# A change to a kernel

A Trainium2 kernel in Tile. Each change is traced through the code before it is run; then its result is given, and at the end why.

## The inputs

From the reference program:

~~~python
D_MODEL = 1024
BATCH = 1
SEQ = 1024
DEPTH = 2
DEC_BATCH = 8
DEC_SEQ = 8
PAST_LEN = 4096
PAGE_SIZE = 128
HEAD_DIM = 64
W_A = D_MODEL // 2
N_Q_HEADS = W_A // HEAD_DIM
N_KV_HEADS = 2
Q_PER_KV = N_Q_HEADS // N_KV_HEADS
W_KV = N_KV_HEADS * HEAD_DIM
WINDOW = 128
ROT_DIM = HEAD_DIM // 4
ROPE_THETA = 500000.0
MASK_VALUE = -1e30
CHUNK = 128
W_B = D_MODEL // 2
N_SG_GROUPS = 8
SG_GROUP_DIM = W_B // N_SG_GROUPS
W_C = D_MODEL // 2
HGRN_HEADS = 4
HGRN_DK = W_C // HGRN_HEADS
HGRN_CHUNK = 64
IN_SIZES = (W_A, W_KV, W_KV, W_A, W_B, W_B, W_B, W_C, W_C, W_C, W_C, D_MODEL, D_MODEL, D_MODEL)
IN_WIDTH = 2 * W_A + 2 * W_KV + 3 * W_B + 4 * W_C + 3 * D_MODEL
EPS = 1e-6
kernel_name = 'hybrid_swa_gmlp_hgrn2_step'
_drawn_inputs = setup_inputs
def setup_inputs(seed: int = 0) -> dict:
    key = jax.random.key(seed)
    ks = jax.random.split(key, 24)
    def nrm(k, shape, scale=1.0):
        return scale * jax.random.normal(k, shape, jnp.float32)
    return {
        'x_prompt': nrm(ks[0], (BATCH, SEQ, D_MODEL)),
        'x_sample': nrm(ks[1], (DEC_BATCH, DEC_SEQ, D_MODEL)),
        'cache_win_k': nrm(ks[2], (DEPTH, DEC_BATCH, WINDOW, N_KV_HEADS, HEAD_DIM)),
        'cache_win_v': nrm(ks[3], (DEPTH, DEC_BATCH, WINDOW, N_KV_HEADS, HEAD_DIM)),
        'state_hgrn': nrm(ks[4], (DEPTH, DEC_BATCH, HGRN_HEADS, HGRN_DK, HGRN_DK), 0.5),
        'c_prompt': nrm(ks[5], (BATCH, D_MODEL)),
        'c_sample': nrm(ks[6], (DEC_BATCH, D_MODEL)),
        'norm_g': 1.0 + nrm(ks[7], (DEPTH, D_MODEL), 0.05),
        'w_ada': nrm(ks[8], (DEPTH, D_MODEL, 3 * D_MODEL), D_MODEL ** -0.5),
        'b_ada': nrm(ks[9], (DEPTH, 3 * D_MODEL), 0.02),
        'w_in': nrm(ks[10], (DEPTH, D_MODEL, IN_WIDTH), D_MODEL ** -0.5),
        'q_norm_g': 1.0 + nrm(ks[11], (DEPTH, HEAD_DIM), 0.05),
        'k_norm_g': 1.0 + nrm(ks[12], (DEPTH, HEAD_DIM), 0.05),
        'sinks': nrm(ks[13], (DEPTH, N_Q_HEADS), 0.5),
        'sg_norm_g': 1.0 + nrm(ks[14], (DEPTH, W_B), 0.05),
        'w_spatial': nrm(ks[15], (DEPTH, N_SG_GROUPS, CHUNK, CHUNK), CHUNK ** -0.5),
        'b_spatial': 1.0 + nrm(ks[16], (DEPTH, N_SG_GROUPS, CHUNK), 0.02),
        'hgrn_lb': nrm(ks[17], (DEPTH, W_C)),
        'hgrn_norm_g': 1.0 + nrm(ks[18], (DEPTH, HGRN_DK), 0.05),
        'w_br_a': nrm(ks[19], (DEPTH, W_A, D_MODEL), W_A ** -0.5),
        'w_br_b': nrm(ks[20], (DEPTH, W_B, D_MODEL), W_B ** -0.5),
        'w_br_c': nrm(ks[21], (DEPTH, W_C, D_MODEL), W_C ** -0.5),
        'w_out': nrm(ks[22], (DEPTH, D_MODEL, D_MODEL), D_MODEL ** -0.5),
    }
def setup_inputs(seed=0):
    import zlib
    import numpy as np
    out = dict(_drawn_inputs(seed))
    spreads = {}
    factors = {'q_norm_g': 22.261, 'sinks': 47.445, 'b_spatial': 5.354, 'hgrn_norm_g': 3.147}
    for name, (base, spread) in spreads.items():
        noise = np.random.default_rng([zlib.crc32(name.encode()), seed]).standard_normal(out[name].shape)
        drawn = base * np.exp(spread * noise) if base else spread * noise
        out[name] = __import__('jax').numpy.asarray(drawn.astype(out[name].dtype))
    for name, factor in factors.items():
        out[name] = (out[name] * factor).astype(out[name].dtype)
    return out
~~~

## The kernel

This version passes the check below. Parts that the changes do not touch are left out, as marked.

~~~python
import math
import numpy as np
import concourse.bacc as bacc
import concourse.bass as bass
import concourse.tile as tile
from concourse import mybir
from concourse.bass_utils import run_bass_kernel_spmd
F32 = mybir.dt.float32
F32R = mybir.dt.float32r
I32 = mybir.dt.int32
U8 = mybir.dt.uint8
AF = mybir.ActivationFunctionType
ALU = mybir.AluOpType
AX = mybir.AxisListType
D = 1024
SEQ = 1024
NB = 8
TS = 8
NTOK = SEQ + NB * TS
EPS = 1e-6
NEG = -1e30
TINY = float(np.finfo(np.float32).tiny)
CH = [(0, 384), (384, 384), (768, 320)]
TT = [(i * 128, 128) for i in range(8)] + [(1024, 64)]
LEV = [1, 2, 4, 8, 16, 32, 64]
MLEV = [1, 2, 4, 8, 16]
def _columns():
    q, k, v, ga, ub, vb, gb, qc, fc, ic, gc, ma, mb, mc = np.cumsum(
        [0, 512, 128, 128, 512, 512, 512, 512, 512, 512, 512, 512, 1024, 1024])
# ... lines 30 to 51 stand in the diff
    c["mask_p"] = np.concatenate([prev, cur], 1).astype(f)
    ms = np.full((128, 2, 192), NEG, f)
# ... lines 54 to 77 left out
def _layout(x):
    f = np.float32
    a = {k: np.asarray(v) for k, v in x.items()}
    L = a["w_in"].shape[0]
    o = {}
    xt = np.concatenate([a["x_prompt"][0], a["x_sample"].reshape(NB * TS, D)], 0)
    o["xT"] = xt.T.reshape(8, 128, NTOK)
# ... lines 85 to 94 stand in the diff
    o["norm_g"] = a["norm_g"].reshape(L, 8, 128).transpose(0, 2, 1)
    o["qkg"] = np.broadcast_to(np.stack([a["q_norm_g"], a["k_norm_g"]], 1)[:, None], (L, 128, 2, 64))
    o["sink_p"] = np.broadcast_to(a["sinks"][:, None], (L, 128, 8))
# ... lines 98 to 115 left out
    for k, v in _consts().items():
        o["c_" + k] = np.ascontiguousarray(v)
    return o, L
# ... lines 119 to 130 stand in the diff
    dp = tc.alloc_tile_pool(name="dram", bufs=1, space=bass.MemoryType.DRAM)
    V, S, G, T = nc.vector, nc.scalar, nc.gpsimd, nc.tensor
    cnt = [0]
    def uid(s):
        cnt[0] += 1
        return f"{s}_{cnt[0]}"
    def slab(n="s", dt=F32):
        return sp.tile([128, 1152], dt, tag="slab", name=uid(n))
    def small(n, w, dt=F32, bufs=2):
        return sm.tile([128, w], dt, tag=n, name=uid(n), bufs=bufs)
    def bank(n="ps"):
        return px.tile([128, 512], F32, tag="aux", name=uid(n))
    def mbank():
        return pm.tile([128, 512], F32, tag="mm", name=uid("mm"))
    def v3(ap, b):
        return ap.rearrange("p (a b) -> p a b", b=b)
    def bc_in(ap, n):
        s = list(ap.shape)
        return ap.unsqueeze(len(s)).to_broadcast(s + [n])
    def bc_mid(ap, n):
        s = list(ap.shape)
        return ap.unsqueeze(1).to_broadcast([s[0], n] + s[1:])
    def cst(name, shape, dt=F32):
        t = cp.tile(shape, dt, tag="c_" + name, name="c_" + name)
# ... lines 155 to 165 stand in the diff
    V.tensor_mul(cT[:, :, 0:9], ctr, cts)
    mask_p = cst("mask_p", [128, 256])
    mask_h = cp.tile([128, len(MLEV), 64], U8, tag="mask_h", name="mask_h")
    mh = slab("mh")
    nc.sync.dma_start(v3(mh[:, 0:len(MLEV) * 64], 64), i["c_mask_h"])
# ... lines 171 to 187 stand in the diff
            V.scalar_tensor_tensor(y, a[:, :w], 1.5, y, ALU.add, ALU.mult)
    lbt = cp.tile([128, L, 4], F32, tag="lbt", name="lbt")
    oml = cp.tile([128, L, 4], F32, tag="oml", name="oml")
    def lower_bounds():
        raw = sm.tile([128, L, 4], F32, tag="lbr", name="lbr", bufs=1)
# ... lines 193 to 203 left out
        V.tensor_mul(raw, raw, bc_mid(mx, L))
        V.tensor_copy(lbt[:, 0], raw[:, 0])
        for l in range(1, L):
# ... lines 207 to 235 stand in the diff
        b = cp.tile([128, 24], F32, tag=f"bada{l}", name=f"bada{l}")
        nc.sync.dma_start(b, i["b_ada"][l])
        bada.append(b)
# ... lines 239 to 241 left out
    side = []
    def pump(n=1):
        for _ in range(n):
            for g in list(side):
                try:
                    next(g)
                except StopIteration:
                    side.remove(g)
    def drain(*gens):
        for g in gens:
            if g in side:
                side.remove(g)
            for _ in g:
                pass
    def prep(parts):
# ... lines 257 to 266 stand in the diff
        for m in range(0, MT_G, 2):
            units.append([(i["w_in"][l, m], 8, 0), (i["w_in"][l, m + 1], 8, 128)])
# ... lines 269 to 278 stand in the diff
            nxt[0] += 1
    def unit():
        w = ready.pop(0)
        return w
    class Main:
        first = False
# ... lines 285 to 289 left out
    M = Main()
    def f_mtile(w, off, kk, rhs, evac, npump=1):
        wh, wl = w
        for c, (t0, n) in enumerate(CH):
            ps = mbank()
            for k in range(kk):
                rh, rl = rhs(c, k)
                a, b = wh[:, k, off:off + 128], wl[:, k, off:off + 128]
                T.matmul(ps[:, 0:n], a, rh, start=k == 0, stop=False)
                T.matmul(ps[:, 0:n], b, rh, start=False, stop=False)
# ... lines 300 to 383 stand in the diff
        pss = bank("lvs")
        tot8 = None
        for a, m in enumerate(LEV):
# ... lines 387 to 432 left out
        for u0 in (0, 4, 8):
# ... lines 434 to 443 left out
        for u0 in (0, 4):
# ... lines 445 to 448 left out
            for u in range(u0, u0 + 4):
# ... lines 450 to 452 left out
                else:
                    V.scalar_tensor_tensor(SA[:, u * 128:u * 128 + 128], SA[:, u * 128 - 128:u * 128],
# ... lines 455 to 461 stand in the diff
        og = slab("og")
        G.memset(og[64:128, 1024:1152], 0.0)
        junk = small("hj", 128, bufs=1)
        for u0 in (0, 4):
            po = bank("po")
            for u in range(u0, u0 + 4):
                d = po[:, (u - u0) * 128:(u - u0) * 128 + 128]
                if u > 0:
                    T.matmul(d, Q[:, u * 128:u * 128 + 128], SA[:, u * 128 - 128:u * 128], start=True, stop=False)
                T.matmul(d, A[:, u * 128:u * 128 + 128], v[:, u * 128:u * 128 + 128], start=u == 0, stop=True)
            for u in range(u0, u0 + 4):
# ... lines 473 to 478 stand in the diff
        T.matmul(po[0:64, 0:128], A[0:64, 1024:1088], v[0:64, 1024:1152], start=False, stop=True)
        S.activation(junk[0:64], po[0:64, 0:128], AF.Square, accum_out=ss[0:64, 8:9])
        V.tensor_mul(og[0:64, 1024:1152], po[0:64, 0:128], gcs[0:64, 1024:1152])
# ... lines 482 to 491 left out
        vv = small("hv", 9)
        V.tensor_scalar(vv, ss, 1.0 / 128, EPS, ALU.mult, ALU.add)
        rs = small("hr", 9)
# ... lines 495 to 498 left out
        for u0 in (0, 4, 8):
# ... lines 500 to 504 left out
            else:
                T.transpose(pk[:, 0:64], og[0:64, 1024:1152], ident[0:64, 0:64])
# ... lines 507 to 534 stand in the diff
        V.tensor_max(mx[:, 0:n], mx[:, 0:n], sink)
# ... lines 536 to 543 left out
        V.reciprocal(rsum[:, 0:n], rsum[:, 0:n])
# ... lines 545 to 551 stand in the diff
        nc.gpsimd.dma_start(o["wvp"][l], v[:, 896:1024])
        nc.gpsimd.dma_start(o["wvs"][l, :, 120:128, :], v[0:64, 1024:1152])
        nc.gpsimd.dma_start(o["wvs"][l, :, 0:120, :], i["cv"][l, :, 8:128, :])
        KS = [[slab("ks", F32R) for _ in range(2)] for _ in range(2)]
        for n0 in (0, 4):
# ... lines 557 to 560 left out
            for a in range(2):
                p = pk[64 * a:64 * a + 64, :]
                hi, lo = KS[a]
# ... lines 564 to 568 left out
        kn = small("kn", 64, bufs=1)
        pk = bank("pkn")
# ... lines 571 to 583 stand in the diff
                S.copy(QS[0:64, a * 512:a * 512 + 512], p)
# ... lines 585 to 587 left out
            k0 = (n - 1) * 128 if n else 0
# ... lines 589 to 609 left out
            for a in range(2):
                for hb in range(nh):
                    pt = bank("pt")
# ... lines 613 to 632 left out
                                    yst[:, 0:1024].rearrange("p (g t) -> p g t", g=4))
# ... lines 634 to 640 stand in the diff
        ck, cv = slab("ck"), slab("cv")
# ... lines 642 to 666 left out
        pt, pn = bank("pts"), bank("ptn")
# ... lines 668 to 689 left out
    def vb_norm(l, VB, ss):
        V.tensor_add(ss[:, 0:9], ss[:, 0:9], ss[:, 9:18])
        V.tensor_scalar(ss[:, 0:9], ss[:, 0:9], 1.0 / 512, EPS, ALU.mult, ALU.add)
        rs = small("brs", 9)
        rsqrt(ss[:, 0:9], rs, 9)
        yield
        for j in range(4):
            for t, (t0, r) in enumerate(TT):
                d = VB[j][0:r, t * 128:t * 128 + 128]
                V.scalar_tensor_tensor(d, d, rs[0:r, t:t + 1], sgg[l][0:r, j * 128:j * 128 + 128], ALU.mult, ALU.mult)
            nc.gpsimd.dma_start(o["sgv"][l, :, j * 128:j * 128 + 128], VB[j][0:64, 1024:1152])
            yield
    def b_consts(l):
        a, b = slab("ws"), slab("ws2")
        ws[l], wss[l], sgg[l] = v3(a[:, 0:1024], 128), v3(b[0:64, 0:512], 64), b[:, 512:1024]
# ... lines 705 to 710 stand in the diff
        for g in gs:
            j, hf = g // 2, (g % 2) * 64
            pz = bank("pz")
            vv = v3(VB[j], 128)[:, :, hf:hf + 64]
# ... lines 715 to 734 left out
    qkg, qg8, sinkp, sinks, sgg, ws, wss, bsp, bsps = ({} for _ in range(9))
    def layer_consts(l):
        def ld(d, name, shape, src):
            t = cp.tile(shape, F32, tag=name, name=uid(name))
            nc.sync.dma_start(t, src)
            d[l] = t
        ld(qkg, "qkg", [128, 2, 64], i["qkg"][l])
        ld(sinkp, "sink_p", [128, 8], i["sink_p"][l])
        ld(sinks, "sink_s", [128, 4], i["sink_s"][l])
        ld(bsp, "bs", [128, 8], i["bs"][l])
        ld(bsps, "bs_s", [64, 8], i["bs_s"][l])
        t = cp.tile([128, 64], F32, tag="qg8", name=uid("qg8"))
        V.tensor_scalar_mul(t, qkg[l][:, 0, :], 0.125)
        qg8[l] = t
# ... lines 749 to 777 stand in the diff
                S.activation(f[:, t0:t0 + n], ps, AF.Sigmoid)
            def ev_q(c, t0, n, ps):
# ... lines 780 to 824 stand in the diff
        for u2 in range(2):
            s = [slab("vb"), slab("vb")]
            VB += s
            def ev_vb(t, r, ps):
                S.copy(s[0][0:r, t * 128:t * 128 + 128], ps[:, 0:128])
# ... lines 830 to 843 stand in the diff
            def ev_gb(t, r, ps):
                sg = small("gs", 256)
                S.activation(sg[0:r], ps, AF.Sigmoid)
                V.tensor_mul(sg[0:r], sg[0:r], ps)
# ... lines 848 to 854 stand in the diff
            yh, yl = [], []
            def load_y(src, gate):
                for kk in range(4):
                    y = slab("yr")
                    nc.sync.dma_start(y[:, 0:NTOK], src[kk])
                    if gate is not None:
                        g = slab("gr")
                        nc.sync.dma_start(g[:, 0:NTOK], gate[kk])
                        G.tensor_mul(y[:, 0:NTOK], y[:, 0:NTOK], g[:, 0:NTOK])
                    a, c = slab("yh", F32R), slab("yl", F32R)
                    split(a[:, 0:NTOK], c[:, 0:NTOK], y[:, 0:NTOK])
# ... lines 866 to 872 stand in the diff
            rhs_y = lambda c, k: (yh[k][:, CH[c][0]:CH[c][0] + CH[c][1]], yl[k][:, CH[c][0]:CH[c][0] + CH[c][1]])
            for j in range(8):
                w = unit()
                M.first = True
                sg = slab("sg")
                def ev_s(c, t0, n, ps):
                    S.activation(sg[:, t0:t0 + n], ps, AF.Sigmoid)
                f_mtile(w, 0, 8, rhs_h, ev_s)
                if j == 0:
                    drain(ly)
# ... lines 883 to 891 left out
        drain(*side)
        Hm = new_H()
# ... lines 894 to 926 stand in the diff
        p.release()
MANUAL = False
def kernel(**inputs):
    arrays, L = _layout(inputs)
    outs = _outputs(L)
    nc = bacc.Bacc("TRN2", target_bir_lowering=False, num_devices=1)
    ins = {k: nc.dram_tensor("in_" + k, a.shape, mybir.dt.from_np(a.dtype), kind="ExternalInput").ap()
           for k, a in arrays.items()}
    ous = {k: nc.dram_tensor("out_" + k, s, F32, kind="ExternalOutput").ap() for k, s in outs.items()}
    with tile.TileContext(nc) as tc:
        if MANUAL:
            with tc.manual_schedule():
                build(tc, ins, ous, L)
        else:
            build(tc, ins, ous, L)
    r = run_bass_kernel_spmd(nc, [{"in_" + k: a for k, a in arrays.items()}], core_ids=[0])
    r = {k: np.asarray(r.results[0]["out_" + k]) for k in outs}
    y = r["yT"].reshape(D, NTOK).T
    yp = np.ascontiguousarray(y[:SEQ]).reshape(1, SEQ, D)
    ys = np.ascontiguousarray(y[SEQ:]).reshape(NB, TS, D)
# ... lines 947 to 949 left out
~~~

## The check

Each version is built for the chip and then run in the instruction-level simulator with its race detector on. The run must end, and the outputs must be finite and agree with the reference within bounds. A version can fail by a data race, a semaphore race, a deadlock, NaN or inf, wrong values, a read of memory that it has not written, or a refusal by the build. The simulator fills memory that was never written with NaN and refuses most reads of bytes that still belong to an earlier tile. Tile gives a tile its slot at its first write; tiles of one tag take their slots in the order in which the code first writes them, while other ready work may be reordered; a deadlock over slots is found when the kernel is built.

## Change 1, to the kernel above

~~~diff
--- before.py
+++ after.py
@@ -30,22 +30,23 @@
     r = np.arange(128)
     pair = lambda o, g: np.concatenate([o + g * 64 + np.arange(64), o + (4 + g) * 64 + np.arange(64)])
     t = []
-    for h in range(4):
-        t += [fc + h * 128 + r, qc + h * 128 + r, ic + h * 128 + r, gc + h * 128 + r]
     t += [pair(ga, g) for g in range(4)]
     t += [k + r, v + r]
     t += [pair(q, g) for g in range(4)]
+    for h in range(4):
+        t += [fc + h * 128 + r, qc + h * 128 + r, ic + h * 128 + r, gc + h * 128 + r]
     for o in (vb, ub, gb):
         t += [o + j * 128 + r for j in range(4)]
-    for o in (mc, ma, mb):
+    for o in (ma, mc, mb):
         t += [o + j * 128 + r for j in range(8)]
     return t
 COLS = _columns()
-MT_C, MT_GA, MT_KV, MT_Q, MT_VB, MT_UB, MT_GB, MT_G = 0, 16, 20, 22, 26, 30, 34, 38
+MT_GA, MT_KV, MT_Q, MT_C, MT_VB, MT_UB, MT_GB, MT_G = 0, 4, 6, 10, 26, 30, 34, 38
 def _consts():
     f = np.float32
     c = {}
     c["ident"] = np.eye(128, dtype=f)
+    c["sel"] = np.ascontiguousarray(np.tile(np.eye(32, dtype=f), (4, 1))[:, :10])
     i = np.arange(128)
     cur = np.where(i[None, :] <= i[:, None], f(0), f(NEG))
     prev = np.where(i[None, :] > i[:, None], f(0), f(NEG))
@@ -85,10 +86,10 @@
     w = a["w_in"][:, :, np.concatenate(COLS)].reshape(L, 8, 128, len(COLS), 128)
     o["w_in"] = w.transpose(0, 3, 2, 1, 4)
     perm = np.concatenate(COLS[MT_GA:MT_GA + 4]) - COLS[MT_GA][0]
-    wb = np.stack([a["w_br_c"], a["w_br_a"][:, perm], a["w_br_b"]], 1)
+    wb = np.stack([a["w_br_a"][:, perm], a["w_br_c"], a["w_br_b"]], 1)
     o["w_br"] = wb.reshape(L, 3, 4, 128, 8, 128).transpose(0, 1, 4, 3, 2, 5)
     o["w_out"] = a["w_out"].reshape(L, 8, 128, 8, 128).transpose(0, 3, 2, 1, 4)
-    o["w_ada"] = a["w_ada"].reshape(L, 8, 128, 3, 1024).transpose(0, 3, 1, 2, 4)
+    o["w_ada"] = a["w_ada"].reshape(L, 8, 128, 24, 128).transpose(0, 3, 2, 1, 4)
     c = np.concatenate([a["c_prompt"], a["c_sample"]], 0)
     o["cT"] = c.T.reshape(8, 128, 9).transpose(1, 0, 2)
     o["b_ada"] = a["b_ada"].reshape(L, 24, 128).transpose(0, 2, 1)
@@ -119,12 +120,13 @@
 def _outputs(L):
     return dict(yT=(8, 128, NTOK), wkp=(L, 128, 128), wvp=(L, 128, 128), hp=(L, 4, 128, 128),
                 wks=(L, NB, 128, 128), wvs=(L, NB, 128, 128), hs=(L, NB, 4, 128, 128), sgv=(L, 64, 512))
+NSLAB = 17
 def build(tc, i, o, L):
     nc = tc.nc
     cp = tc.alloc_tile_pool(name="const", bufs=1)
     hp = tc.alloc_tile_pool(name="h", bufs=1)
     wp = tc.alloc_tile_pool(name="w", bufs=2)
-    sp = tc.alloc_tile_pool(name="slab", bufs=18)
+    sp = tc.alloc_tile_pool(name="slab", bufs=NSLAB)
     sm = tc.alloc_tile_pool(name="small", bufs=2)
     pm = tc.alloc_tile_pool(name="pmm", bufs=4, space=bass.MemoryType.PSUM)
     px = tc.alloc_tile_pool(name="paux", bufs=4, space=bass.MemoryType.PSUM)
@@ -155,11 +157,12 @@
         nc.sync.dma_start(t, i["c_" + name])
         return t
     ident = cst("ident", [128, 128])
+    sel = cst("sel", [128, 10])
     ones = cp.tile([128, 128], F32, tag="ones", name="ones")
     V.memset(ones, 1.0)
     cT = cp.tile([128, 8, 32], F32, tag="cT", name="cT")
-    ctr = sm.tile([128, 8, 9], F32, tag="ctr", name="ctr", bufs=1)
-    cts = sm.tile([128, 8, 9], F32, tag="cts", name="cts", bufs=1)
+    ctr = v3(slab("ctr")[:, 0:72], 9)
+    cts = v3(slab("cts")[:, 0:72], 9)
     nc.sync.dma_start(ctr, i["cT"])
     G.memset(cT, 0.0)
     S.activation(cts, ctr, AF.Sigmoid)
@@ -171,17 +174,13 @@
     V.tensor_copy(mask_h, v3(mh[:, 0:len(MLEV) * 64], 64))
     cos = cst("cos", [128, 9, 8])
     sin = cst("sin", [128, 9, 8])
-    tril = cst("tril", [128, 128])
-    trilb = cst("trilb", [64, 64])
     blk = cst("blk", [64, 8])
-    qb_s = cp.tile([128, 8, 64], F32, tag="qb_s", name="qb_s")
-    G.memset(qb_s, 0.0)
     def rsqrt(v, out, w):
-        y = out
-        it = small("rs_i", w, I32)
+        y, r = out, out.shape[0]
+        it = small("rs_i", 18, I32)[0:r]
         V.tensor_scalar(it[:, :w], v.bitcast(I32), 1, None, ALU.arith_shift_right)
         V.tensor_scalar(y.bitcast(I32), it[:, :w], -1, 0x5F3759DF, ALU.mult, ALU.add)
-        a = small("rs_a", w)
+        a = small("rs_a", 18)[0:r]
         for _ in range(3):
             V.tensor_mul(a[:, :w], y, y)
             V.scalar_tensor_tensor(a[:, :w], a[:, :w], -0.5, v, ALU.mult, ALU.mult)
@@ -207,29 +206,32 @@
             V.tensor_add(lbt[:, l], lbt[:, l - 1], raw[:, l])
         V.tensor_sub(lbt, lbt, bc_mid(raw[:, 0], L))
         V.tensor_scalar(oml, lbt, -1.0, 1.0, ALU.mult, ALU.add)
-    def ada(l, adaT, adaA, rounds):
-        for r in rounds:
+    def ada(l, kts):
+        adaT = ada_t[l]
+        for p in range(0, len(kts), 2):
             ps = bank("ada")
-            for k in range(8):
+            for a in range(2):
                 wa = slab("wa")
-                nc.sync.dma_start(wa[:, 0:1024], i["w_ada"][l, r, k])
-                for c in range(4):
-                    T.matmul(ps[32 * c:32 * c + 32, 0:256], cT[:, k, :], wa[:, c * 256:c * 256 + 256],
-                             start=k == 0, stop=k == 7, tile_position=(0, 32 * c))
-                yield
+                nc.sync.dma_start(v3(wa[:, 0:1024], 128), i["w_ada"][l, kts[p + a]])
+                for e in range(2):
+                    for c in range(4):
+                        k = 2 * c + e
+                        T.matmul(ps[32 * c:32 * c + 32, a * 128:a * 128 + 128], cT[:, k, :],
+                                 wa[:, k * 128:k * 128 + 128], start=e == 0, stop=e == 1, tile_position=(0, 32 * c))
             sb = slab("adas")
             S.copy(sb[:, 0:256], ps[:, 0:256])
             yield
             pt = bank("adat")
-            for hf in range(2):
-                T.transpose(pt[:, hf * 128:hf * 128 + 128], sb[:, hf * 128:hf * 128 + 128], ident)
-            av = adaT[:, r * 8:r * 8 + 8, :].rearrange("p (c h) n -> p c h n", h=2)
-            bv = bada[l][:, r * 8:r * 8 + 8].rearrange("p (c h) -> p c h", h=2)
-            for hf in range(2):
-                V.tensor_add(av[:, :, hf, :], v3(pt[:, hf * 128:hf * 128 + 128], 32)[:, :, 0:9],
-                             bc_in(bv[:, :, hf], 9))
-            if r == 1:
-                V.scalar_tensor_tensor(adaA, adaT[:, 8:16, :], 1.0, bc_in(gnorm[l][:, :], 9), ALU.add, ALU.mult)
+            for a in range(2):
+                T.matmul(pt[:, a * 16:a * 16 + 10], sb[:, a * 128:a * 128 + 128], sel, start=True, stop=True)
+            for a in range(2):
+                kt = kts[p + a]
+                d, b = adaT[:, kt, :], bada[l][:, kt:kt + 1]
+                if 8 <= kt < 16:
+                    V.tensor_scalar(d, pt[:, a * 16:a * 16 + 9], b, 1.0, ALU.add, ALU.add)
+                    V.tensor_scalar_mul(d, d, gnorm[l][:, kt - 8:kt - 7])
+                else:
+                    V.tensor_scalar_add(d, pt[:, a * 16:a * 16 + 9], b)
             yield
     bada, gnorm = [], []
     for l in range(L):
@@ -257,10 +259,12 @@
         wh = wp.tile([128, 8, 256], F32R, tag="wh", name=uid("wh"))
         wl = wp.tile([128, 8, 256], F32R, tag="wl", name=uid("wl"))
         for ap, kk, off in parts:
-            raw = wp.tile([128, 8, 128], F32, tag="wr", name=uid("wr"), bufs=2)
-            nc.sync.dma_start(raw[:, 0:kk], ap)
-            S.copy(wh[:, 0:kk, off:off + 128], raw[:, 0:kk])
-            V.tensor_sub(wl[:, 0:kk, off:off + 128], raw[:, 0:kk], wh[:, 0:kk, off:off + 128].bitcast(F32))
+            for k0 in range(0, kk, 4):
+                raw = wp.tile([128, 4, 128], F32, tag="wr", name=uid("wr"), bufs=3)
+                nc.sync.dma_start(raw, ap[:, k0:k0 + 4])
+                hi = wh[:, k0:k0 + 4, off:off + 128]
+                S.copy(hi, raw)
+                V.tensor_sub(wl[:, k0:k0 + 4, off:off + 128], raw, hi.bitcast(F32))
         return wh, wl
     units = []
     for l in range(L):
@@ -269,10 +273,11 @@
         for b in range(3):
             for j in range(8):
                 units.append([(i["w_in"][l, MT_G + 8 * b + j], 8, 0), (i["w_br"][l, b, j], 4, 128)])
-        for j in range(0, 8, 2):
+        for j in range(0, 4, 2):
             units.append([(i["w_out"][l, j], 8, 0), (i["w_out"][l, j + 1], 8, 128)])
     ready = []
     nxt = [0]
+    NPC = 2
     def prefetch():
         if nxt[0] < len(units):
             ready.append(prep(units[nxt[0]]))
@@ -300,84 +305,102 @@
                 T.matmul(ps[:, 0:n], a, rl, start=False, stop=k == kk - 1)
             evac(c, t0, n, ps[:, 0:n])
             M.group_end(npump)
-    def t_unit(H, evac, npump=1):
+    def t_unit(H, Hs, evac, npump=1):
         wh, wl = unit()
         M.first = True
         for t, (t0, r) in enumerate(TT):
             c, off = t // 3, (t % 3) * 128
             ps = mbank()
-            for k in range(8):
-                a, b = H[c][:, 0, k, off:off + r], H[c][:, 1, k, off:off + r]
-                T.matmul(ps[0:r, 0:256], a, wh[:, k, :], start=k == 0, stop=False)
-                T.matmul(ps[0:r, 0:256], a, wl[:, k, :], start=False, stop=False)
-                T.matmul(ps[0:r, 0:256], b, wh[:, k, :], start=False, stop=k == 7)
-            evac(t, r, ps[0:r, 0:256])
+            if r == 128:
+                for k in range(8):
+                    a, b = H[c][:, 0, k, off:off + r], H[c][:, 1, k, off:off + r]
+                    T.matmul(ps[:, 0:256], a, wh[:, k, :], start=k == 0, stop=False)
+                    T.matmul(ps[:, 0:256], a, wl[:, k, :], start=False, stop=False)
+                    T.matmul(ps[:, 0:256], b, wh[:, k, :], start=False, stop=k == 7)
+                evac(t, r, ps[:, 0:256])
+            else:
+                for k in range(8):
+                    a = Hs[:, k, :]
+                    T.matmul(ps[:, 0:256], a, wh[:, k, :], start=k == 0, stop=False)
+                    T.matmul(ps[:, 0:256], a, wl[:, k, :], start=False, stop=k == 7)
+                tm = small("tp", 256, bufs=1)
+                S.copy(tm[0:64], ps[64:128, 0:256])
+                V.tensor_add(tm[0:64], tm[0:64], ps[0:64, 0:256])
+                evac(t, r, tm[0:64])
             M.group_end(npump)
+    def sample_h(H2):
+        hs = hp.tile([128, 8, 128], F32R, tag="Hs", name=uid("Hs"))
+        S.copy(hs[:, :, 0:64], H2[:, 0, :, 256:320].bitcast(F32))
+        S.copy(hs[:, :, 64:128], H2[:, 1, :, 256:320].bitcast(F32))
+        return hs
     def split(dst_h, dst_l, src):
         S.copy(dst_h, src)
         V.tensor_sub(dst_l, src, dst_h.bitcast(F32))
     def new_H():
         return [hp.tile([128, 2, 8, n], F32R, tag=f"H{c}", name=uid("H")) for c, (t0, n) in enumerate(CH)]
-    def pre_norm(X, ssq, adaT, adaA):
+    def chunk(n="u"):
+        return small(n, 384)
+    def rstd_bc(c, ssq):
+        t0, n = CH[c]
+        tl = [(a, min(128, n - a)) for a in range(0, n, 128)]
         ps = bank("ss")
-        for t, (t0, r) in enumerate(TT):
-            T.matmul(ps[0:r, t:t + 1], ssq[:, t0:t0 + r], ones[:, 0:1], start=True, stop=True)
-        vv = small("nv", 9)
-        V.memset(vv[:, 8:9], 1.0)
-        V.tensor_scalar(vv[:, 0:8], ps[:, 0:8], 1.0 / D, EPS, ALU.mult, ALU.add)
-        V.tensor_scalar(vv[0:64, 8:9], ps[0:64, 8:9], 1.0 / D, EPS, ALU.mult, ALU.add)
-        rs = small("nr", 9)
-        rsqrt(vv, rs, 9)
-        dg = slab("dg")
-        for t, (t0, r) in enumerate(TT):
-            V.tensor_scalar_mul(dg[0:r, t0:t0 + r], ident[0:r, 0:r], rs[0:r, t:t + 1])
-        H = new_H()
-        for c, (t0, n) in enumerate(CH):
-            pb = bank("rb")
-            if c < 2:
-                T.matmul(pb[:, 0:n], ones, dg[:, t0:t0 + n], start=True, stop=True)
-            else:
-                T.matmul(pb[:, 0:256], ones, dg[:, t0:t0 + 256], start=True, stop=True)
-                T.matmul(pb[:, 256:320], ones[0:64, :], dg[0:64, 1024:1088], start=True, stop=True)
-            npr = min(n, SEQ - t0)
-            for k in range(8):
-                u = slab("nu")
-                V.tensor_mul(u[:, 0:n], X[k][:, t0:t0 + n], pb[:, 0:n])
-                V.tensor_scalar(u[:, 0:npr], u[:, 0:npr], adaA[:, k, 0:1], adaT[:, k, 0:1], ALU.mult, ALU.add)
-                if npr < n:
-                    us = v3(u[:, npr:n], TS)
-                    V.tensor_mul(us, us, bc_in(adaA[:, k, 1:9], TS))
-                    V.tensor_add(us, us, bc_in(adaT[:, k, 1:9], TS))
-                split(H[c][:, 0, k, :], H[c][:, 1, k, :], u[:, 0:n])
-        return H
-    def sumsq(X, k, ssq):
-        if k == 0:
-            S.activation(ssq[:, 0:NTOK], X[:, 0:NTOK], AF.Square)
-        else:
-            q = slab("sq")
-            S.activation(q[:, 0:NTOK], X[:, 0:NTOK], AF.Square)
-            V.tensor_add(ssq[:, 0:NTOK], ssq[:, 0:NTOK], q[:, 0:NTOK])
+        for t, (a, r) in enumerate(tl):
+            T.matmul(ps[0:r, t:t + 1], ssq[:, a:a + r], ones[:, 0:1], start=True, stop=True)
+        vv = small("nv", 3)
+        V.memset(vv, 1.0)
+        nf = n // 128
+        V.tensor_scalar(vv[:, 0:nf], ps[:, 0:nf], 1.0 / D, EPS, ALU.mult, ALU.add)
+        if nf < 3:
+            V.tensor_scalar(vv[0:64, 2:3], ps[0:64, 2:3], 1.0 / D, EPS, ALU.mult, ALU.add)
+        rs = small("nr", 3)
+        rsqrt(vv, rs, 3)
+        dg = chunk()
+        for t, (a, r) in enumerate(tl):
+            V.tensor_scalar_mul(dg[0:r, a:a + r], ident[0:r, 0:r], rs[0:r, t:t + 1])
+        pb = bank("rb")
+        nn = nf * 128
+        T.matmul(pb[:, 0:nn], ones, dg[:, 0:nn], start=True, stop=True)
+        if nn < n:
+            T.matmul(pb[:, nn:n], ones[0:64, :], dg[0:64, nn:n], start=True, stop=True)
+        return pb
+    def modulate(l, k, u, t0, n):
+        npr = max(0, min(n, SEQ - t0))
+        adaT = ada_t[l]
+        if npr:
+            V.tensor_scalar(u[:, 0:npr], u[:, 0:npr], adaT[:, 8 + k, 0:1], adaT[:, k, 0:1], ALU.mult, ALU.add)
+        if npr < n:
+            us = v3(u[:, npr:n], TS)
+            V.tensor_mul(us, us, bc_in(adaT[:, 8 + k, 1:9], TS))
+            V.tensor_add(us, us, bc_in(adaT[:, k, 1:9], TS))
+    def norm_chunk(l, c, X, ssq, Hc):
+        t0, n = CH[c]
+        pb = rstd_bc(c, ssq)
+        yield
+        for k in range(8):
+            u = chunk()
+            V.tensor_mul(u[:, 0:n], X[k][:, t0:t0 + n], pb[:, 0:n])
+            modulate(l, k, u, t0, n)
+            split(Hc[:, 0, k, :], Hc[:, 1, k, :], u[:, 0:n])
+            if k % 2:
+                yield
     def hgrn(l, h, f, q, v, gcs, spill):
         V.tensor_scalar(f[:, 0:NTOK], f[:, 0:NTOK], oml[:, l, h:h + 1], lbt[:, l, h:h + 1], ALU.mult, ALU.add)
         V.tensor_scalar_max(f[:, 0:NTOK], f[:, 0:NTOK], TINY)
         K = slab("hk")
         V.tensor_scalar(K[:, 0:NTOK], f[:, 0:NTOK], -1.0, 1.0, ALU.mult, ALU.add)
-        e = slab("he")
+        Q = slab("hq")
+        V.tensor_mul(Q[:, 0:NTOK], q[:, 0:NTOK], f[:, 0:NTOK])
+        e = q
         G.tensor_mul(e[:, 0:NTOK], q[:, 0:NTOK], K[:, 0:NTOK])
-        Q = q
-        V.tensor_mul(Q[:, 0:NTOK], Q[:, 0:NTOK], f[:, 0:NTOK])
-        s0 = slab("s0")
-        nc.sync.dma_start(v3(s0[:, 0:1024], 128), i["s0"][l, h])
-        yield
-        pd = bank("dg")
-        for t, (t0, r) in enumerate(TT):
-            T.matmul(pd[0:r, t:t + 1], e[:, t0:t0 + r], ones[:, 0:1], start=True, stop=True)
-        dg = small("hd", 9)
-        V.tensor_copy(dg[:, 0:8], pd[:, 0:8])
-        V.tensor_copy(dg[0:64, 8:9], pd[0:64, 8:9])
+        yield
         A = slab("ha")
-        G.tensor_mul(v3(A[:, 0:1024], 128), bc_mid(ident, 8), bc_in(dg[:, 0:8], 128))
-        G.tensor_scalar_mul(A[0:64, 1024:1088], ident[0:64, 0:64], dg[0:64, 8:9])
+        for u0 in (0, 4):
+            pd = bank("dg")
+            T.matmul(pd, ones, e[:, u0 * 128:u0 * 128 + 512], start=True, stop=True)
+            V.tensor_mul(v3(A[:, u0 * 128:u0 * 128 + 512], 128), v3(pd, 128), bc_mid(ident, 4))
+        pd = bank("dgs")
+        T.matmul(pd[:, 0:64], ones, e[:, 1024:1088], start=True, stop=True)
+        V.tensor_mul(A[0:64, 1024:1088], pd[0:64, 0:64], ident[0:64, 0:64])
         tt = slab("ht")
         tot = f[:, 0:NTOK]
         off = 0
@@ -455,7 +478,10 @@
                                            tot[:, u:u + 1], d, ALU.mult, ALU.add)
             yield
         nc.gpsimd.dma_start(o["hp"][l, h], SA[:, 896:1024])
-        qd = qb_s.rearrange("p b (c t) -> p (b c) t", t=TS)
+        qb = slab("qb")
+        G.memset(qb[:, 0:512], 0.0)
+        qb_s = v3(qb[:, 0:512], 64)
+        qd = v3(qb[:, 0:512], TS)
         V.tensor_copy(qd[:, 0:64:9, :], v3(Q[:, 1024:1088], TS))
         ss = small("hss", 9)
         V.memset(ss[:, 8:9], 1.0)
@@ -473,6 +499,8 @@
                 S.activation(junk, po[:, (u - u0) * 128:(u - u0) * 128 + 128], AF.Square, accum_out=ss[:, u:u + 1])
             V.tensor_mul(og[:, u0 * 128:u0 * 128 + 512], po, gcs[:, u0 * 128:u0 * 128 + 512])
             yield
+        s0 = slab("s0")
+        nc.sync.dma_start(v3(s0[:, 0:1024], 128), i["s0"][l, h])
         po = bank("pos")
         for b in range(8):
             T.matmul(po[0:64, 0:128], qb_s[:, b, :], s0[:, b * 128:b * 128 + 128], start=b == 0, stop=False)
@@ -507,28 +535,30 @@
                 S.mul(yc[:, 1024:1088], pk[:, 0:64], hg)
             yield
         nc.gpsimd.dma_start(spill[h], yc[:, 0:NTOK])
-    def norm_rope(s, g):
+    def norm_rope(s, r, t, nt, nh, g):
+        w, m = nt * nh * 64, nt * nh
+        s = s[0:r, 0:w]
         sq = slab("rq")
-        S.activation(sq, s, AF.Square)
+        S.activation(sq[0:r, 0:w], s, AF.Square)
         ss = small("rss", 18)
-        V.tensor_reduce(ss, v3(sq, 64), AX.X, ALU.add)
-        V.tensor_scalar(ss, ss, 1.0 / 64, EPS, ALU.mult, ALU.add)
+        V.tensor_reduce(ss[0:r, 0:m], v3(sq[0:r, 0:w], 64), AX.X, ALU.add)
+        V.tensor_scalar(ss[0:r, 0:m], ss[0:r, 0:m], 1.0 / 64, EPS, ALU.mult, ALU.add)
         rs = small("rrs", 18)
-        rsqrt(ss, rs, 18)
-        V.tensor_mul(v3(s, 64), v3(s, 64), bc_in(rs, 64))
-        G.tensor_mul(v3(s, 64), v3(s, 64), bc_mid(g, 18))
-        yield
-        s4 = s.rearrange("p (a h d) -> p a h d", h=2, d=64)
+        rsqrt(ss[0:r, 0:m], rs[0:r, 0:m], m)
+        V.tensor_mul(v3(s, 64), v3(s, 64), bc_in(rs[0:r, 0:m], 64))
+        G.tensor_mul(v3(s, 64), v3(s, 64), bc_mid(g[0:r], m))
+        yield
+        s4 = s.rearrange("p (a h d) -> p a h d", h=nh, d=64)
         x1, x2 = s4[:, :, :, 0:8], s4[:, :, :, 8:16]
-        cb = cos.unsqueeze(2).to_broadcast([128, 9, 2, 8])
-        sb = sin.unsqueeze(2).to_broadcast([128, 9, 2, 8])
-        t = [sq[:, j * 144:j * 144 + 144].rearrange("p (a h d) -> p a h d", h=2, d=8) for j in range(4)]
-        V.tensor_mul(t[0], x1, cb)
-        V.tensor_mul(t[1], x2, sb)
-        V.tensor_mul(t[2], x1, sb)
-        V.tensor_mul(t[3], x2, cb)
-        V.tensor_sub(x1, t[0], t[1])
-        V.tensor_add(x2, t[2], t[3])
+        cb = cos[0:r, t:t + nt].unsqueeze(2).to_broadcast([r, nt, nh, 8])
+        sb = sin[0:r, t:t + nt].unsqueeze(2).to_broadcast([r, nt, nh, 8])
+        x = [sq[0:r, j * 144:j * 144 + 8 * m].rearrange("p (a h d) -> p a h d", h=nh, d=8) for j in range(4)]
+        V.tensor_mul(x[0], x1, cb)
+        V.tensor_mul(x[1], x2, sb)
+        V.tensor_mul(x[2], x1, sb)
+        V.tensor_mul(x[3], x2, cb)
+        V.tensor_sub(x1, x[0], x[1])
+        V.tensor_add(x2, x[2], x[3])
         yield
     def softmax(P, cols, mx, sink, n, w):
         nm = small("snm", 8)
@@ -545,7 +575,7 @@
         for a in range(n):
             V.tensor_scalar_mul(cols(a), cols(a), rsum[:, a:a + 1])
     def attention(l, q, k, v, spill):
-        yield from norm_rope(k, qkg[l][:, 1, :])
+        yield from norm_rope(k, 128, 0, 9, 2, qkg[l][:, 1, :])
         nc.gpsimd.dma_start(o["wkp"][l], k[:, 896:1024])
         nc.gpsimd.dma_start(o["wks"][l, :, 120:128, :], k[0:64, 1024:1152])
         nc.gpsimd.dma_start(o["wks"][l, :, 0:120, :], i["ck"][l, :, 8:128, :])
@@ -571,13 +601,17 @@
         T.transpose(pk[:, 0:64], k[0:64, 1024:1152], ident[0:64, 0:64])
         S.copy(kn, pk[:, 0:64])
         yield
-        for g in range(4):
-            yield from norm_rope(q[g], qg8[l])
+        yield from norm_rope(q[0], 128, 0, 2, 8, qg8[l])
         yst = None
         for n in range(8):
+            if n % 2 == 0:
+                p = n // 2 + 1
+                nr = norm_rope(q[p], 128 if p < 4 else 64, 2 * p, 2 if p < 4 else 1, 8, qg8[l])
+                yield from nr
             pq = bank("pq")
             for g in range(4):
-                T.transpose(pq[:, g * 128:g * 128 + 128], q[g][:, n * 128:n * 128 + 128], ident)
+                o_ = (n % 2) * 512 + g * 128
+                T.transpose(pq[:, g * 128:g * 128 + 128], q[n // 2][:, o_:o_ + 128], ident)
             QS = slab("qs", F32R)
             for a in range(2):
                 p = pq[64 * a:64 * a + 64, :]
@@ -634,7 +668,7 @@
             yield
         pq = bank("pqs")
         for g in range(4):
-            T.transpose(pq[:, g * 64:g * 64 + 64], q[g][0:64, 1024:1152], ident[0:64, 0:64])
+            T.transpose(pq[:, g * 64:g * 64 + 64], q[4][0:64, g * 128:g * 128 + 128], ident[0:64, 0:64])
         qt = slab("qts")
         S.copy(qt[:, 0:256].rearrange("p (b g t) -> p g b t", b=8, g=4),
                pq[:, 0:256].rearrange("p (g b t) -> p g b t", g=4, b=8))
@@ -705,6 +739,9 @@
         nc.sync.dma_start(ws[l], i["ws"][l])
         nc.sync.dma_start(wss[l], i["ws_s"][l])
         nc.sync.dma_start(sgg[l], i["sg_g"][l])
+        tril, trilb = b[:, 1024:1152], a[0:64, 1024:1088]
+        nc.sync.dma_start(tril, i["c_tril"])
+        nc.sync.dma_start(trilb, i["c_trilb"])
         G.tensor_mul(ws[l], ws[l], bc_mid(tril, 8))
         G.tensor_mul(wss[l], wss[l], bc_mid(trilb, 8))
     def spatial(l, VB, UB, gs):
@@ -749,29 +786,88 @@
         t = cp.tile([128, 1], F32, tag="hg", name=uid("hg"))
         nc.sync.dma_start(t, i["hg"][l])
         return t
-    X = []
-    ssq = slab("ssq")
-    lower_bounds()
-    ada_t = []
-    for l in range(L):
-        ada_t.append((cp.tile([128, 24, 9], F32, tag=f"adaT{l}", name=f"adaT{l}"),
-                      cp.tile([128, 8, 9], F32, tag=f"adaA{l}", name=f"adaA{l}")))
-    prefetch()
+    ada_t = [cp.tile([128, 24, 9], F32, tag=f"adaT{l}", name=f"adaT{l}") for l in range(L)]
+    w_first = prep(units[0])
+    nxt[0] = 1
+    X, ssq = [], slab("ssq")
     for k in range(8):
         x = slab("x")
         nc.sync.dma_start(x[:, 0:NTOK], i["xT"][k])
         X.append(x)
-        sumsq(x, k, ssq)
-    for _ in ada(0, *ada_t[0], (1, 0)):
-        pass
-    side.append(ada(0, *ada_t[0], (2,)))
+        if k == 0:
+            S.activation(ssq[:, 0:NTOK], x[:, 0:NTOK], AF.Square)
+        else:
+            sq = slab("sq")
+            S.activation(sq[:, 0:NTOK], x[:, 0:NTOK], AF.Square)
+            V.tensor_add(ssq[:, 0:NTOK], ssq[:, 0:NTOK], sq[:, 0:NTOK])
+    H = new_H()
+    rbs = slab("rbs")
+    for c, (t0, n) in enumerate(CH):
+        pb = rstd_bc(c, ssq[:, t0:t0 + n])
+        S.copy(rbs[:, t0:t0 + n], pb[:, 0:n])
+    for k in range(8):
+        (G if k % 2 else V).tensor_mul(X[k][:, 0:NTOK], X[k][:, 0:NTOK], rbs[:, 0:NTOK])
     x_dram = i["xT"]
+    lower_bounds()
     for l in range(L):
-        adaT, adaA = ada_t[l]
-        hg = layer_consts(l)
-        H = pre_norm(X, ssq, adaT, adaA)
         rhs_h = lambda c, k: (H[c][:, 0, k, :], H[c][:, 1, k, :])
         yd = [dp.tile([4, 128, NTOK], F32, tag=f"y{l}{b}", name=f"y{l}{b}") for b in range(4)]
+        def ev_ga(ga):
+            def ev(c, t0, n, ps):
+                S.activation(ga[:, t0:t0 + n], ps, AF.Sigmoid)
+                V.tensor_mul(ga[:, t0:t0 + n], ga[:, t0:t0 + n], ps)
+            return ev
+        if l == 0:
+            wh, wl = w_first
+            pss = [[mbank() if m * 3 + c < 4 else bank("first") for c in range(3)] for m in range(2)]
+            for k in range(8):
+                for _ in ada(0, [k, 8 + k]):
+                    pass
+                modulate(0, k, X[k][:, 0:NTOK], 0, NTOK)
+                for c, (t0, n) in enumerate(CH):
+                    split(H[c][:, 0, k, :], H[c][:, 1, k, :], X[k][:, t0:t0 + n])
+                for m in range(2):
+                    for c, (t0, n) in enumerate(CH):
+                        ps = pss[m][c]
+                        rh, rl = rhs_h(c, k)
+                        a, b = wh[:, k, m * 128:m * 128 + 128], wl[:, k, m * 128:m * 128 + 128]
+                        T.matmul(ps[:, 0:n], a, rh, start=k == 0, stop=False)
+                        T.matmul(ps[:, 0:n], b, rh, start=False, stop=False)
+                        T.matmul(ps[:, 0:n], a, rl, start=False, stop=k == 7)
+                if k == 3:
+                    prefetch()
+            for m in range(2):
+                ga = slab("ga")
+                ev = ev_ga(ga)
+                for c, (t0, n) in enumerate(CH):
+                    ev(c, t0, n, pss[m][c][:, 0:n])
+                nc.gpsimd.dma_start(yd[3][m], ga[:, 0:NTOK])
+            del X, ssq, rbs, x, sq
+            side.append(ada(0, list(range(16, 24))))
+        hg = layer_consts(l)
+        for g2 in range(1 if l == 0 else 0, 2):
+            w = unit()
+            M.first = True
+            for j in range(2):
+                ga = slab("ga")
+                f_mtile(w, 128 * j, 8, rhs_h, ev_ga(ga))
+                nc.gpsimd.dma_start(yd[3][2 * g2 + j], ga[:, 0:NTOK])
+        Hs = sample_h(H[2])
+        k, v = slab("ts"), slab("ts")
+        G.memset(k[64:128, 1024:1152], 0.0)
+        def ev_copy(a, b):
+            def ev(t, r, ps):
+                S.copy(a[0:r, t * 128:t * 128 + 128], ps[:, 0:128])
+                S.copy(b[0:r, t * 128:t * 128 + 128], ps[:, 128:256])
+            return ev
+        t_unit(H, Hs, ev_copy(k, v))
+        q = [slab("tq") for _ in range(5)]
+        for u2 in range(2):
+            def ev_q2(t, r, ps):
+                o_ = (t % 2) * 512 + u2 * 256
+                S.copy(q[t // 2][0:r, o_:o_ + 256], ps)
+            t_unit(H, Hs, ev_q2)
+        side.append(attention(l, q, k, v, yd[0]))
         for h in range(4):
             f, q = slab("f"), slab("q")
             def ev_f(c, t0, n, ps):
@@ -780,45 +876,18 @@
                 S.mul(q[:, t0:t0 + n], ps, 128.0 ** -0.5)
             w = unit()
             M.first = True
-            f_mtile(w, 0, 8, rhs_h, ev_f)
-            f_mtile(w, 128, 8, rhs_h, ev_q)
+            f_mtile(w, 0, 8, rhs_h, ev_f, NPC)
+            f_mtile(w, 128, 8, rhs_h, ev_q, NPC)
             v, gcs = slab("v"), slab("gc")
             def ev_vg(t, r, ps):
                 S.copy(v[0:r, t * 128:t * 128 + 128], ps[:, 0:128])
                 g = gcs[0:r, t * 128:t * 128 + 128]
                 S.activation(g, ps[:, 128:256], AF.Sigmoid)
                 V.tensor_mul(g, g, ps[:, 128:256])
-            t_unit(H, ev_vg)
-            side.append(hgrn(l, h, f, q, v, gcs, yd[0]))
-        for g2 in range(2):
-            w = unit()
-            M.first = True
-            for j in range(2):
-                ga = slab("ga")
-                def ev_ga(c, t0, n, ps):
-                    S.activation(ga[:, t0:t0 + n], ps, AF.Sigmoid)
-                    V.tensor_mul(ga[:, t0:t0 + n], ga[:, t0:t0 + n], ps)
-                f_mtile(w, 128 * j, 8, rhs_h, ev_ga)
-                nc.gpsimd.dma_start(yd[3][2 * g2 + j], ga[:, 0:NTOK])
-        def t_slabs(n):
-            s = [slab("ts") for _ in range(n)]
-            for x in s:
-                G.memset(x[64:128, 1024:1152], 0.0)
-            return s
-        def ev_copy(a, b):
-            def ev(t, r, ps):
-                S.copy(a[0:r, t * 128:t * 128 + 128], ps[:, 0:128])
-                S.copy(b[0:r, t * 128:t * 128 + 128], ps[:, 128:256])
-            return ev
-        k, v = t_slabs(2)
-        t_unit(H, ev_copy(k, v))
-        q = []
-        for _ in range(2):
-            s = t_slabs(2)
-            q += s
-            t_unit(H, ev_copy(*s))
-        drain(*side)
-        side.append(attention(l, q, k, v, yd[1]))
+            t_unit(H, Hs, ev_vg, NPC)
+            if h == 0:
+                drain(*side)
+            side.append(hgrn(l, h, f, q, v, gcs, yd[1]))
         VB, UB = [], []
         bss = small("bss", 18)
         V.memset(bss, 1.0)
@@ -830,14 +899,13 @@
                 S.copy(s[1][0:r, t * 128:t * 128 + 128], ps[:, 128:256])
                 jk = small("gs", 256)
                 S.activation(jk[0:r], ps, AF.Square, accum_out=bss[0:r, u2 * 9 + t:u2 * 9 + t + 1])
-            t_unit(H, ev_vb, 4)
+            t_unit(H, Hs, ev_vb)
         b_consts(l)
-        vn = vb_norm(l, VB, bss)
-        side.append(vn)
+        side.append(vb_norm(l, VB, bss))
         for u2 in range(2):
             s = [slab("ub"), slab("ub")]
             UB += s
-            t_unit(H, ev_copy(*s), 4)
+            t_unit(H, Hs, ev_copy(*s))
         drain(*side)
         for u2 in range(2):
             spatial(l, VB, UB, range(4 * u2, 4 * u2 + 4))
@@ -848,7 +916,7 @@
                 for j in range(2):
                     d = UB[2 * u2 + j][0:r, t * 128:t * 128 + 128]
                     V.tensor_mul(d, d, sg[0:r, j * 128:j * 128 + 128])
-            t_unit(H, ev_gb)
+            t_unit(H, Hs, ev_gb)
             side.append(yb_out(UB, (2 * u2, 2 * u2 + 1), yd[2]))
         merged = []
         for b in range(3):
@@ -866,7 +934,7 @@
                     yh.append(a)
                     yl.append(c)
                     yield
-            ly = load_y(yd[b], yd[3] if b == 1 else None)
+            ly = load_y(yd[b], yd[3] if b == 0 else None)
             if b == 2:
                 drain(*side)
             side.append(ly)
@@ -894,33 +962,73 @@
         for c, (t0, n) in enumerate(CH):
             for j in range(8):
                 split(Hm[c][:, 0, j, :], Hm[c][:, 1, j, :], merged[j][:, t0:t0 + n])
-        rhs_m = lambda c, k: (Hm[c][:, 0, k, :], Hm[c][:, 1, k, :])
-        if l + 1 < L:
-            side.append(ada(l + 1, *ada_t[l + 1], (1, 0, 2)))
-            ssq = slab("ssq")
+        del yh, yl, merged
+        last = l + 1 == L
+        if not last:
+            H = new_H()
             x_new = dp.tile([8, 128, NTOK], F32, tag=f"x{l}", name=f"x{l}")
         else:
             x_new = o["yT"]
+        wo = {}
+        def load_wo(j):
+            a, b = slab("woh", F32R), slab("wol", F32R)
+            a, b = v3(a[:, 0:1024], 128), v3(b[:, 0:1024], 128)
+            for k0 in (0, 4):
+                raw = wp.tile([128, 4, 128], F32, tag="wr", name=uid("wr"), bufs=3)
+                nc.sync.dma_start(raw, i["w_out"][l, j][:, k0:k0 + 4])
+                S.copy(a[:, k0:k0 + 4], raw)
+                V.tensor_sub(b[:, k0:k0 + 4], raw, a[:, k0:k0 + 4].bitcast(F32))
+            wo[j] = (a, b, 0)
+        for j in (0, 2):
+            a, b = unit()
+            wo[j], wo[j + 1] = (a, b, 0), (a, b, 128)
+            prefetch() if j == 0 else None
         X = []
-        for j in range(8):
-            if j % 2 == 0:
-                w = unit()
-                M.first = True
-            x = slab("x")
-            nc.sync.dma_start(x[:, 0:NTOK], x_dram[j])
-            def ev_o(c, t0, n, ps):
+        for c, (t0, n) in enumerate(CH):
+            ssq = small("ssqc", 384, bufs=1)
+            for j in range(8):
+                if c == 0:
+                    if j + 4 < 8:
+                        load_wo(j + 4)
+                    x = slab("x")
+                    nc.sync.dma_start(x[:, 0:NTOK], x_dram[j])
+                    X.append(x)
+                x = X[j]
+                wh, wl, off = wo[j]
+                ps = mbank()
+                for k in range(8):
+                    a, b = wh[:, k, off:off + 128], wl[:, k, off:off + 128]
+                    rh, rl = Hm[c][:, 0, k, :], Hm[c][:, 1, k, :]
+                    T.matmul(ps[:, 0:n], a, rh, start=k == 0, stop=False)
+                    T.matmul(ps[:, 0:n], b, rh, start=False, stop=False)
+                    T.matmul(ps[:, 0:n], a, rl, start=False, stop=k == 7)
                 npr = min(n, SEQ - t0)
-                V.scalar_tensor_tensor(x[:, t0:t0 + npr], ps[:, 0:npr], adaT[:, 16 + j, 0:1], x[:, t0:t0 + npr],
+                V.scalar_tensor_tensor(x[:, t0:t0 + npr], ps[:, 0:npr], ada_t[l][:, 16 + j, 0:1], x[:, t0:t0 + npr],
                                        ALU.mult, ALU.add)
                 if npr < n:
                     tm = small("om", 64)
-                    V.tensor_mul(v3(tm, TS), v3(ps[:, npr:n], TS), bc_in(adaT[:, 16 + j, 1:9], TS))
+                    V.tensor_mul(v3(tm, TS), v3(ps[:, npr:n], TS), bc_in(ada_t[l][:, 16 + j, 1:9], TS))
                     V.tensor_add(x[:, SEQ:NTOK], x[:, SEQ:NTOK], tm)
-            f_mtile(w, 128 * (j % 2), 8, rhs_m, ev_o)
-            nc.gpsimd.dma_start(x_new[j], x[:, 0:NTOK])
-            if l + 1 < L:
-                sumsq(x, j, ssq)
-                X.append(x)
+                if not last:
+                    if j == 0:
+                        S.activation(ssq[:, 0:n], x[:, t0:t0 + n], AF.Square)
+                    else:
+                        sq = chunk()
+                        S.activation(sq[:, 0:n], x[:, t0:t0 + n], AF.Square)
+                        V.tensor_add(ssq[:, 0:n], ssq[:, 0:n], sq[:, 0:n])
+                if last:
+                    nc.sync.dma_start(x_new[j][:, t0:t0 + n], x[:, t0:t0 + n])
+                elif c == 2:
+                    nc.gpsimd.dma_start(x_new[j], x[:, 0:NTOK])
+                pump(1)
+            if c == 0 and not last:
+                side.append(ada(l + 1, [kt for a in range(8) for kt in (a, 8 + a)] + list(range(16, 24))))
+            if c == 1:
+                prefetch()
+            if not last:
+                if c == 1:
+                    drain(*side)
+                side.append(norm_chunk(l + 1, c, X, ssq, H[c]))
         drain(*side)
         x_dram = x_new
     for p in (dp, px, pm, sm, sp, wp, hp, cp):
~~~

### Trace

**Step 1. Hunks in order.**
- Column list: ga, k/v, q, then hgrn; branch order a, c, b; new constant `sel` [128,10].
- `_layout`: `w_br` reordered; `w_ada` becomes [L,24,128,8,128].
- Slab pool: 18 slots become 17. `ctr`/`cts` move to slabs; `tril`, `trilb` and `qb_s` leave the const pool; the rsqrt scratch gets one width.
- `ada(l, kts)`: two column tiles per trip, two aux banks, slabs `wa`, `adas`.
- `prep`: `raw` of 4x128, three slots. Only two w_out units per layer remain.
- `t_unit`: the 64-token tile uses `Hs`. `rstd_bc`, `modulate` and `norm_chunk` replace `pre_norm`.
- `hgrn`, `norm_rope`, `attention`, `b_consts`: new slabs and layouts.
- Main flow: layer 0 start, reordered branches, chunked w_out with `load_wo`, and side generators `ada(l + 1, ...)` and `norm_chunk(l + 1, ...)`.

**Step 2. Unit numbering.** `MT_GA, MT_KV, MT_Q, MT_C = 0, 4, 6, 10` matches 4+2+4+16 tiles, so vb starts at 26. Units per layer: 19+24+2=45. `w_first` is unit 0, `k == 3` prefetches unit 1, and `g2=1` pops unit 1 (ga tiles 2, 3). The k/v pop needs unit 2, which relies on `M.group_end`; its body is left out. `yd[0]` is attention, with gate `yd[3]` at `b == 0`, and `w_br` has a first. Consistent.

**Step 3. The ada arithmetic.** For `a=0`, c=0: e=0 starts with k=0, e=1 stops with k=1. For c=3, k=6 and 7. Each c writes its own quadrant, and each pair closes before columns 128:256 start in the same bank. The Trainium skill's PSUM page has `first_mm` clear bits over bank x quadrant and leave data, so the finished columns 0:128 survive. `sel` row 32c+m has a one in column m, so the four partial sums are added. `cT` columns 9:32 are zero by `G.memset(cT, 0.0)`. The result [128,10] lands at `a*16`, and 9 columns are read. Good.

**Step 4. Layer 0 start.** `pss` takes 4 mm banks and 2 aux banks; `ada` needs the other 2 aux banks. Does `modulate(0, k, ...)` find its scalars? Trip k=0 exhausts `ada(0, [0, 8])` first; k=4 exhausts `[4, 12]`; k=7 `[7, 15]`. Every trip runs ada to its end before `modulate`, so layer 0 reads only written columns.

**Step 5. The 64-token tile.** `Hs` is 64 high columns then 64 low ones, and both are written by `sample_h`. PSUM rows 64:128 hold low times weights, copied to `tm[0:64]`, then rows 0:64 are added. Only one tensor input of that add is in PSUM. This even adds low x low. Legal, with matching values.

**Step 6. Attention layout.** Tile t goes to `q[t // 2]` at `(t % 2) * 512`. For n=0, q[0]; n=3, q[1] at 512; n=7, q[3] at 512; samples use `q[4][0:64]`. Norms: q[0] first, then p=1 at n=0, through p=4 at n=6, always before use. `norm_rope` for p=4 is confined to 64 rows. `k` rows 64:128 of its last tile are memset. The slab peak here includes left-out lines, so it cannot be formed.

**Step 7. hgrn.** `e = q` overwrites q after Q has been formed from it, in code order. `ones` transposed times `e` gives column sums on every row, and the multiply by `ident` keeps the diagonal. The `qb` slab is cleared at 0:512 before the diagonal copy.

**Step 8. Slabs in the output phase.** `load_wo(4..7)` holds 8 slabs and `x` holds 8: 16 of 17. Does `ada(1)` deadlock on one slot? Its first `wa` is done after its matmuls, the second `wa` follows, then `adas` after both; each can reuse the single slot. `chunk()` and `ssqc` are in the small pool. It fits with one rotating slot.

**Step 9. Weight slots at c==1.** `prefetch()` wants a third `wh` while two w_out units are held. At c=2, j=0 and 1 finish the first unit's reads. Their mm banks depend only on evacuations coded before the prefetch, so PE can proceed and free the slot. No cycle.

**Step 10. Who writes `ada_t[1]` before `norm_chunk(1, 0)` reads it?** At l=0 after c=0, `side` gets ada with kts `[0,8,1,9,2,10,...]`, then norm_chunk. `pump(1)` calls `next` once on each. ada yields after `S.copy(sb...)` and again after its adds: two pumps per pair. norm_chunk yields after `rstd_bc`, then after every odd k.
- c=1, j=0: ada computes and copies pair (0,8), adaT not yet written; norm forms `pb`.
- c=1, j=1: ada writes columns 0 and 8; norm then runs k=0 and **k=1**.
- k=1 reads `adaT[:, 9, 0:1]` and `adaT[:, 1, 0:1]`. Those are written at j=3, when ada finishes pair (1,9).
- c=1, j=2: norm runs k=2,3, still with only columns 0 and 8 written.
- c=1, j=4: norm runs k=6,7; ada has finished only pairs 0 and 1.

**Step 11. Could something close this?** `drain(*side)` stands at the end of c==1, after these reads were already traced. Tracked dependencies follow code order: the later ada write becomes a write after the read, so it cannot supply the value. `adaT1` is its own const-pool tile with no memset, and the layer 0 ada writes only `adaT0`. The columns are therefore unwritten bytes when `V.tensor_scalar(u[:, 0:npr], ...)` takes them as pointer scalars; npr is 384 at c=0. This happens on every schedule.

**Step 12. Remaining places.** Hm[0] is last read at c=0, j=7, before H[0]'s first write, so that tag turns over. The `tril` parts of the two `b_consts` slabs do not overlap the other views. The SBUF total needs left-out tiles; the visible savings (a slab, `qb_s`, one KiB-scale `raw` reduction, masks) roughly match `Hs`, `u`, `ssqc` and `tp`.

**Step 13. Weighing.** The certain fault is the read of `adaT1` columns 1 and 9 at c=1, j=1. NaN would follow from it as a consequence, but the unwritten read comes first. A slab deadlock in the left-out attention or hgrn lines remains only possible. The forecast is a failure by reading never-written memory.

Verdict before the run: it reads memory that it has not written, or goes out of bounds (chance of passing: 4 in 100).

### Result

The version deadlocked.

~~~text
DeadlockException: Deadlock detected!
Tile nv_1405_12285 (needed by I-12286, InstMemset from kernel.py::350) is waiting for a slot of tag 'nv' of pool 'small' (bufs=2); all of that tag's slots are held by nv_1275_11346, nv_1369_11987.
Tile hss_1943_16864 (needed by I-16865, InstMemset from kernel.py::487) is waiting for a slot of tag 'hss' of pool 'small' (bufs=2); all of that tag's slots are held by hss_1797_15470, hss_1870_16167.
Tile wr_1039_9000 (needed by I-9001, InstDMACopy from kernel.py::264) is waiting for a slot of tag 'wr' of pool 'w' (bufs=3); all of that tag's slots are held by wr_1027_8862, wr_1028_8866, wr_1029_8870.
Tile wh_1025_8860 (needed by I-8864, InstTensorCopy from kernel.py::266) is waiting for a slot of tag 'wh' of pool 'w' (bufs=2); all of that tag's slots are held by wh_1001_8698, wh_988_8562.
Tile mm_1030_8874 (needed by I-8875, InstMatmult from kernel.py::303) is waiting for a slot of tag 'mm' of pool 'pmm' (bufs=4); all of that tag's slots are held by mm_1020_8788, mm_1021_8803, mm_1022_8818, mm_1024_8834.
Tile yl_1019_8785 (needed by I-8787, InstTensorTensor from kernel.py::338) is waiting for a slot of tag 'slab' of pool 'slab' (bufs=17); all of that tag's slots are held by mg_900_7658, mg_917_7812, mg_930_7948, mg_943_8084, mg_956_8220, mg_969_8356, mg_982_8492, mg_995_8628, sg_999_8671, yh_1007_8714, yh_1011_8746, yh_1015_8778, yh_1018_8784, yl_1008_8715, yl_1012_8747, yl_1016_8779, yr_1017_8782.
If the tiles on a line above must be live at the same time, raise bufs= for their tag or give some of them another tag.
  line 1044, in kernel: with tile.TileContext(nc) as tc:
~~~

## Trying a fix

The slab line gives the source of the stop: its 17 holders are eight `mg`, `sg_999`, four `yh`, three `yl` and `yr_1017`. That is `load_y` at `b == 1`, fourth `kk`. `split` must write `yl_1019` while `yr_1017` is still its source, and `merged`, `sg` and the earlier halves all await later matmuls. The need is 8+1+8+1 = 18, and the change cut the pool from 18 to `NSLAB = 17`. The mm, wh and wr lines queue behind it. A repair must stage y outside the slabs: another slab costs 4608 bytes per partition, while `chunk()` already has its two slots. Step 10's separate fault, `norm_chunk` outrunning `ada(l + 1, ...)`, is mended too, by finishing the shift and scale pairs before `norm_chunk` is queued.

~~~diff
--- before.py
+++ after.py
@@ -924,12 +924,13 @@
             def load_y(src, gate):
                 for kk in range(4):
-                    y = slab("yr")
-                    nc.sync.dma_start(y[:, 0:NTOK], src[kk])
-                    if gate is not None:
-                        g = slab("gr")
-                        nc.sync.dma_start(g[:, 0:NTOK], gate[kk])
-                        G.tensor_mul(y[:, 0:NTOK], y[:, 0:NTOK], g[:, 0:NTOK])
                     a, c = slab("yh", F32R), slab("yl", F32R)
-                    split(a[:, 0:NTOK], c[:, 0:NTOK], y[:, 0:NTOK])
+                    for t0, n in CH:
+                        y = chunk()
+                        nc.sync.dma_start(y[:, 0:n], src[kk, :, t0:t0 + n])
+                        if gate is not None:
+                            g = chunk()
+                            nc.sync.dma_start(g[:, 0:n], gate[kk, :, t0:t0 + n])
+                            G.tensor_mul(y[:, 0:n], y[:, 0:n], g[:, 0:n])
+                        split(a[:, t0:t0 + n], c[:, t0:t0 + n], y[:, 0:n])
                     yh.append(a)
                     yl.append(c)
@@ -1023,5 +1024,6 @@
                 pump(1)
             if c == 0 and not last:
-                side.append(ada(l + 1, [kt for a in range(8) for kt in (a, 8 + a)] + list(range(16, 24))))
+                drain(ada(l + 1, [kt for a in range(8) for kt in (a, 8 + a)]))
+                side.append(ada(l + 1, list(range(16, 24))))
             if c == 1:
                 prefetch()
~~~

`load_y` now peaks at 8+1+8 = 17 slabs. The `y` and `g` chunks fill the two `u` slots, and neither waits for a later chunk, so they rotate. No space is added. The scale pairs are complete before any `modulate` of layer 1, and `ada` needs only the one slab that `load_wo` and `x` leave free. The risks are left-out lines and output-phase or layer 1 deadlocks that the first one hid. A pass is more likely than not. Chance of passing: 77 in 100.

The patched version passed the check.

The run confirms that staging y in `chunk()` and draining the scale pairs together pass; neither hunk was run alone, and nothing was run on a chip. The patch cures the fault, giving up whole-row loads and the interleaving of those pairs with chunk 1 in the code. Placing the message at `b == 1` guesses at left-out lines. "all await later matmuls" fits the halves; `merged` is held until the later `split(Hm[c][:, 0, j, :], ...)`, and the use of `sg` after `drain(ly)` stands in left-out lines. "A repair must stage y outside the slabs" is too strict: with `drain(ly)` moved before the first write of `sg`, the count would also be 8+8+1 = 17. That was not run.

## Why change 1 failed

The deciding rule comes from the message and the text under "The check": a tile takes a slot at its first write, and the build stops if none can be freed. In `split` the source must outlive the first write of its second result. Before the change `bufs=18` met the peak of the merge with nothing to spare.

The second fault, which steps 10 and 11 found, turns on code order. A tracked dependency gives a read only the writes coded before it, so a generator that outruns its producer reads bytes that the producer has not yet written, here bytes that nothing has written. Before the change `drain(*side)` at the end of a layer completed `ada` before `pre_norm` of the next layer was coded. The deadlocked build never reached a run that could show this read.

On a chip. The build stops while the instructions are being ordered, so no program exists and nothing reaches a chip.

The trace in hindsight. Step 1 noted "18 slots become 17", but no step counted the branch merge. Step 8, "It fits with one rotating slot", counted only the output phase, and step 6 gave up its sum. The printed lines gave most of the count: the last split of `merged[j]` keeps eight tiles alive, `load_y` builds eight halves, and `sg` precedes `drain(ly)`. With the source `y` that makes 18. That the `merged` tiles are slabs is shown only by the message, because the lines that make them are left out.

Step 13 called the slab deadlock "only possible" and looked for it in attention or hgrn. It also ranked a simulator fault first, although a build failure comes earlier.

The second fault of steps 10 and 11 holds on recount, but no run showed it alone. The patched version lacks it, since the pairs are drained before `norm_chunk` is queued.

To carry over. When a change takes a slot from a shared tag, count the live tiles in each phase that uses it, including a source still needed when the last result of a split is first written.
